# A change to a kernel

A Trainium2 kernel in raw Bass. Each change is traced through the code before it is run; then its result is given, and at the end why.

## The inputs

From the reference program:

~~~python
D_MODEL = 2048
BATCH = 1
SEQ = 512
DEPTH = 1
PLE_DIM = 256
ATT_HEADS = 16
ATT_HD = 64
ATT_W = ATT_HEADS * ATT_HD
ROT_DIM = ATT_HD // 4
ROPE_THETA = 500000.0
DILATION_CFG = ((128, 1), (512, 4), (2048, 16))
HG_HEADS = 8
HG_DK = 128
HG_DV = 128
HG_W = HG_HEADS * HG_DV
HG_F = HG_HEADS * HG_DK
HG_CHUNK = 64
MIX_W = ATT_W + HG_W
SPLITS = (ATT_W, ATT_W, ATT_W, ATT_W,
          HG_F, HG_F, HG_F, HG_W, HG_W)
IN_W = sum(SPLITS)
SPLIT_IDX = [int(i) for i in np.cumsum(SPLITS)[:-1]]
EPS = 1e-6
NEG = -1e30
DEPTH_2 = 2
HEAD_DIM = 128
RET_HEADS = 6
RET_W = RET_HEADS * HEAD_DIM
RET_CHUNK = 128
DIFF_HEADS = 4
DIFF_QK = HEAD_DIM // 2
DIFF_W = DIFF_HEADS * HEAD_DIM
Q_BLOCK = 128
LRU_W = 768
LRU_BLOCKS = 8
LRU_BW = LRU_W // LRU_BLOCKS
CONV_W = 4
LRU_C = 8.0
D_MIX = RET_W + DIFF_W + LRU_W
SPLIT_SIZES = (RET_W, RET_W, RET_W, RET_W,
               DIFF_W, DIFF_W, DIFF_W, DIFF_W,
               LRU_W, LRU_W)
D_IN = sum(SPLIT_SIZES)
def setup_inputs(seed=0):
    out = dict(first_inputs(seed))
    for name, value in second_inputs(seed + 1).items():
        if name != "x":
            out[name + "_2"] = value
    return out
def setup_inputs(seed=0):
    import zlib
    import numpy as np
    out = dict(_drawn_inputs(seed))
    spreads = {}
    factors = {'lb_fwd': 8.0,
     'lb_bwd': 8.0,
     'diff_lambda_k1_2': 2.853,
     'diff_subln_g_2': 3.597,
     'lru_ba_2': 64.0,
     'lru_bx_2': 63.673,
     'lru_conv_b_2': 3.939}
    for name, (base, spread) in spreads.items():
        noise = np.random.default_rng([zlib.crc32(name.encode()), seed]).standard_normal(out[name].shape)
        drawn = base * np.exp(spread * noise) if base else spread * noise
        out[name] = __import__('jax').numpy.asarray(drawn.astype(out[name].dtype))
    for name, factor in factors.items():
        out[name] = (out[name] * factor).astype(out[name].dtype)
    return out
~~~

## The kernel

This version passes the check below. Parts that the changes do not touch are left out, as marked.

~~~python
import math
from contextlib import ExitStack
import numpy as np
import concourse.bass as bass
from concourse import mybir
F32 = mybir.dt.float32
F32R = mybir.dt.float32r
U8 = mybir.dt.uint8
I32 = mybir.dt.int32
ACT = mybir.ActivationFunctionType
ALU = mybir.AluOpType
AX = mybir.AxisListType
P = 128
S = 512
D = 2048
KT = D // P
EPS = 1e-6
NEG = -1e30
ROWS = 36
# ... lines 20 to 26 stand in the diff
                 "gate_read", "sq_used")
ATT_W, ATT_HD = 1024, 64
HG_HEADS = 8
PAIRS = 8
LAYERS = 2
RET_HEADS, DIF_HEADS, LRU_TILES = 6, 4, 6
CHUNK_DECAY = [math.exp(128 * math.log1p(-2.0 ** (-5.0 - h))) for h in range(RET_HEADS)]
LRU_BW = 96
T_PP, T_HGG, T_HG, T_ATT, T_OUT, T_PG, T_L2 = 0, 2, 10, 42, 74, 90, 106
R_LX, R_RET, R_DIF, R_LG, R_OUT, PER_LAYER = 0, 6, 30, 46, 52, 68
NT = T_L2 + LAYERS * PER_LAYER
G_PRE, G_POST, G_PLE, G_HG, LBF, LBB = 0, 16, 32, 48, 49, 65
PAR1 = 81
G2_PRE, G2_POST, G2_SUB, CONV_W, CONV_B, BA, BX, LAM = 0, 16, 32, 33, 57, 63, 69, 75
# ... lines 41 to 54 left out
GROUPED = dict(scores={0: 0, 4: 1, 8: 2, 12: 3}, softmax={1: 0, 5: 1, 9: 2, 13: 3}, turn={4: 0, 8: 1, 12: 2},
               values={8: 0, 12: 1}, turn_late={0: 3}, values_late={0: 2, 4: 3}, last=4, back=6, out=5, dif_out=6, v_copy=4)
ATT_POINTS = dict(scores={0: 0, 4: 1, 8: 2, 12: 3}, softmax={1: 0, 5: 1, 9: 2, 13: 3})
LAST_PAIR = dict(scores={0: 0, 2: 1, 6: 2, 10: 3}, softmax={1: 0, 4: 1, 8: 2, 12: 3})
class Tile:
    def __init__(self, c, *terms):
        self.c, self.terms = c, terms
    def plus(self, n):
        return Tile(self.c + n, *self.terms)
    def times(self, k, add=0):
        v = self.c * k + add
        for m, i in self.terms:
            v = i * (m * k) + v
        return v
    def pair(self):
        v = self.c // 2
        for m, i in self.terms:
            v = i * (m // 2) + v
        return v
    @property
    def odd(self):
        return self.c % 2
def build(nc, wt, xT, pT, pos1, pos2, par1, par2, dlam, gw, cst, idn, masks, bias, dec, cmask, out):
    ctx = ExitStack()
    with ctx:
        sems = {}
        def sb(name, shape, dt=F32):
            return ctx.enter_context(nc.sbuf_tensor(name, shape, dt))
        def sem(name):
            if name not in sems:
                sems[name] = ctx.enter_context(nc.semaphore(name))
            return sems[name]
        tabs = nc.dram_tensor("rope_tables", [6, P, S], F32, kind="Internal").ap()
        e_dram = nc.dram_tensor("e_scratch", [KT, P, S], F32, kind="Internal").ap()
        RAW = sb("w_raw", [P, 2, KT * P])
        WH = sb("w_high", [P, KT, P], F32R)
        WL = sb("w_low", [P, KT, P], F32R)
        UH = sb("u_high", [P, KT, S], F32R)
        UL = sb("u_low", [P, KT, S], F32R)
        MIX = sb("mixed", [P, KT, S])
        W = sb("work", [P, ROWS, S])
        work_at = nc.sbuf_base - ROWS * S * 4
        XW = nc.alloc_sbuf_tensor_at("next_weights", [P, 16, S], F32R, offset=work_at + E_ROW * S * 4)
        XV = nc.alloc_sbuf_tensor_at("out_weights", [P, 8, S], F32R, offset=work_at + X_ROW * S * 4)
        MSK = sb("level_masks", [P, 8, P], U8)
        ONES = sb("ones", [P, P])
        IDN = sb("identity", [P, P])
        PR1 = sb("params_1", [P, PAR1])
        PR2 = sb("params_2", [P, LAYERS, PAR2])
        LB = sb("lower_bounds", [P, 4, 8])
        DL = sb("lambda_vectors", [P, LAYERS * 4, 64])
# ... lines 106 to 110 left out
        Z = [ctx.enter_context(nc.psum_tensor(f"z{i}", [P, S], F32)) for i in range(2)]
        SC = [ctx.enter_context(nc.psum_tensor(f"scores{i}", [P, S], F32)) for i in range(2)]
        TP = [ctx.enter_context(nc.psum_tensor(f"turned{i}", [P, S], F32)) for i in range(2)]
        OB = ctx.enter_context(nc.psum_tensor("o_bank", [P, S], F32))
        VB = ctx.enter_context(nc.psum_tensor("v_bank", [P, S], F32))
        def row(r, n=1):
            return W[:, r, :] if n == 1 else W[:, r:r + n, :]
        def view(r, off, dims):
            a = W[:]
            return bass.AP(a.tensor, r * S + off, [a.ap[0]] + dims)
        H = 0
        E = E_ROW
        SQ0, SQ1, ACC, RSTD = 32, 33, 34, 35
# ... lines 124 to 143 left out
        SPARE = {2: SC[0], 3: SC[1]}
        PG_BANK = {2: SC[0], 3: SC[1]}
        LX_BANK = {2: SC[0], 3: SC[1], 4: TP[0], 5: TP[1]}
        XHI, XLO = (0, 8), (4, 12)
        def four(r, buf=None):
            return (XW if buf is None else buf)[:, r, :].rearrange("p (k c) -> p k c", k=4)
        PH, PL = UL[:, 12:14, :], UL[:, 14:16, :]
        ROOT = TP[1]
        SPLIT_BANK, SUM_BANK, ROOTS = [TP[0], VB], SC[1], [TP[1], SC[1]]
# ... lines 153 to 159 stand in the diff
        def _(sp):
            def load(t):
                sp.dma_start(RAW[:, t.odd, :], wt[t.times(1)]).then_inc(sem("w_raw1" if t.odd else "w_raw0"), 16)
            for q in range(4):
                c = slice(q * 512, q * 512 + 512)
                sp.dma_start(RAW[:, 0, c], wt[0][:, c]).then_inc(sem(f"w_first{q}" if q < 3 else "w_raw0"), 16)
            for g in range(4):
                sp.dma_start(W[:, H + 4 * g:H + 4 * g + 4, :], xT[4 * g:4 * g + 4].rearrange("m p t -> p m t")
                             ).then_inc(sem(f"x{g}_loaded"), 16)
                if g == 0:
                    load(Tile(1))
            with sp.Fori(1, NT // 2) as g:
                for o in range(2):
                    t = Tile(o, (2, g))
                    sp.wait_ge(sem("l_ready"), t.times(4, -4))
# ... lines 175 to 181 stand in the diff
        def _(pool):
            for n, name in enumerate(REUSE_SIGNALS):
                pool.memset(PRIME[:, n:n + 1], 0.0).then_inc(sem(name), PRIMED)
            pool.memset(PRIME[:, len(REUSE_SIGNALS):], 0.0).then_inc(sem("tables_out"), 16)
            def low_parts(t):
                for q in range(4):
                    pool.wait_ge(sem("h_ready"), t.times(4, q + 1))
                    pool.tensor_tensor(
                        WL[:, 4 * q:4 * q + 4, :], RAW[:, t.odd, 512 * q:512 * q + 512].rearrange("p (k c) -> p k c", k=4),
                        WH[:, 4 * q:4 * q + 4, :].bitcast(F32), ALU.subtract).then_inc(sem("l_ready"), 1)
            def low_parts_apart(t, x, buf=None):
                for q in range(4):
                    pool.wait_ge(sem("h_ready"), t.times(4, q + 1))
# ... lines 195 to 208 stand in the diff
            low_parts_apart(Tile(T_OUT), 0, XV)
            low_parts(Tile(T_OUT + 1))
            with pool.Fori(T_OUT // 2 + 1, T_PG // 2) as i:
                for o in range(2):
                    low_parts(Tile(o, (2, i)))
            for first, count in ((T_PG, KT), (T_L2, PER_LAYER), (T_L2 + PER_LAYER, PER_LAYER)):
                for x in range(2):
                    low_parts_apart(Tile(first + x), x)
                middle = R_OUT // 2 if count == PER_LAYER else count // 2
                with pool.Fori(1, middle) as i:
                    for o in range(2):
                        low_parts(Tile(first + o, (2, i)))
                if middle < count // 2:
                    low_parts_apart(Tile(first + R_OUT), 0, XV)
                    low_parts(Tile(first + R_OUT + 1))
# ... lines 224 to 230 stand in the diff
                bank = Z[t.odd] if spare is None else spare
                if q == 0 and spare is None:
                    if t.c in (T_HGG, T_HGG + 1) and not t.terms:
                        pe.wait_ge(sem("e_out"), 16)
                    else:
                        pe.wait_ge(sem("z_free"), t.times(1, 1 - T_HGG - behind))
                pe.wait_ge(sem("l_ready"), t.times(4, q + 1))
                for k in range(4 * q, 4 * q + 4):
                    if gen is not None:
                        pe.wait_ge(sem("u_ready"), gen * 16 + k + 1)
                    for n, (w, u) in enumerate(((WH, UH), (WH, UL), (WL, UH))):
                        mm = pe.matmul(bank[:], w[:, k, :], u[:, k, :], start=(k == 0 and n == 0),
                                       stop=(k == KT - 1 and n == 2))
                mm.then_inc(sem("w_free"), 1)
            def three_tiles(t, gen, g, n, at):
                pe.wait_ge(sem("z_free"), t.times(1, -T_HGG - 1))
                for half, cols in enumerate(HALVES):
                    for q in range(4):
                        if half == 0:
                            pe.wait_ge(sem("l_ready"), t.times(4, 8 + q + 1))
                        for k in range(4 * q, 4 * q + 4):
# ... lines 252 to 258 left out
                            for x, bank in enumerate((Z[0], Z[1], SC[0])):
                                for i, (w, u) in enumerate(((hi, UH), (hi, UL), (lo, UH))):
                                    mm = pe.matmul(bank[:, cols], w[x], u[:, k, cols], start=(k == 0 and i == 0),
                                                   stop=(k == KT - 1 and i == 2))
                            if half == 0 and k == at:
                                sum_second_half(n)
                        if half == 1:
                            mm.then_inc(sem("w_free"), 3)
            def split_tile(t, n, g, at):
                pe.wait_ge(sem("z_free"), t.times(1, -1 - T_HGG))
                for half, cols in enumerate(HALVES):
                    for q in range(4):
                        if half == 0:
                            pe.wait_ge(sem("l_ready"), t.times(4, q + 1))
                        for k in range(4 * q, 4 * q + 4):
                            for i, (w, u) in enumerate(((WH, UH), (WH, UL), (WL, UH))):
                                mm = pe.matmul(SPLIT_BANK[half][:, cols], w[:, k, :], u[:, k, cols], start=(k == 0 and i == 0),
                                               stop=(k == KT - 1 and i == 2))
                        if half == 1:
                            mm.then_inc(sem("w_free"), 1)
                            if q == at:
                                sum_first_half(n, g)
                    if half == 0:
                        mm.then_inc(sem("z_half"), 1)
            def sum_first_half(n, g):
                c = HALVES[0]
                pe.wait_ge(sem("sq_used"), PRIMED + n + 15)
                pe.matmul(SUM_BANK[:, c], ONES[:], row(ACC)[:, c], start=True, stop=False)
                pe.wait_ge(sem("sq_half"), g + 1)
                pe.matmul(SUM_BANK[:, c], ONES[:], row(SQ1)[:, c], start=False, stop=True).then_inc(sem("sum_half"), 1)
            def sum_second_half(n):
                c = HALVES[1]
                pe.matmul(OB[:, c], ONES[:], row(ACC)[:, c], start=True, stop=False)
                pe.wait_ge(sem("sq_ready"), n + 16)
                pe.matmul(OB[:, c], ONES[:], row(SQ1)[:, c], start=False, stop=True).then_inc(sem("sq_used"), 1)
            def pair_step(t, k, gen, block=1):
                q = k // 4
                if k == 0:
                    pe.wait_ge(sem("z_free"), t.times(1, -T_HGG if block == 1 else -T_HGG - 1))
                if k % 4 == 0:
                    pe.wait_ge(sem("l_ready"), t.times(4, 4 + q + 1))
# ... lines 300 to 303 left out
                for x in range(2):
                    for n, (w, u) in enumerate(((hi, UH), (hi, UL), (lo, UH))):
                        mm = pe.matmul(FIRST[block][x][:], w[x], u[:, k, :], start=(k == 0 and n == 0),
                                       stop=(k == KT - 1 and n == 2))
                if k % 4 == 3:
                    mm.then_inc(sem("w_free"), 2)
            def two_tiles(t, gen):
                for k in range(KT):
                    pair_step(t, k, gen, 2)
            def third_tiles(t):
                for s in range(2):
                    for q in range(4):
                        quarter(t.plus(2 + s), q, spare=None if s else OUT_BANK)
# ... lines 317 to 327 stand in the diff
                    mm = pe.transpose(bank[:, c * P:(c + 1) * P], src[:, c * P:(c + 1) * P], IDN[:])
                mm.then_inc(sem(done), 1)
            def small_level(j, n, bank, slot):
                if n == 0:
                    pe.wait_ge(sem("qk_ready"), j * 4 + 1)
                else:
                    pe.wait_ge(sem("cf_ready"), j * ROUNDS + n)
                    pe.wait_ge(sem("cb_ready"), j * ROUNDS + n)
                for x in range(0, S, 32):
# ... lines 337 to 339 left out
                    mm = pe.matmul(bank[o:o + 32, at:at + 32], kk, qq, start=True, stop=True)
# ... lines 341 to 351 left out
            def hg_work(j, p):
                if p == 1:
                    turn_v(row(VT), (sem("z_free"), j * 4 + (T_HG + 4 - T_HGG)), "hv_turned")
                    for n in range(3):
                        mm = small_level(j, n, SC[0], n)
                    mm.then_inc(sem("lv_done"), 1)
                if p == 5:
                    pe.wait_ge(sem("cmp_free"), PRIMED + j * 2)
                    for n in range(3, 6):
                        small_level(j, n, SC[1], n - 3)
# ... lines 362 to 365 left out
                if p == 9:
# ... lines 367 to 369 left out
                    for c in range(3):
                        t, u = slice(c * P, (c + 1) * P), slice((c + 1) * P, (c + 2) * P)
                        pe.transpose(TP[0][:, t], row(KF)[:, t], IDN[:])
                        mm = pe.transpose(TP[1][:, t], row(KB)[:, u], IDN[:])
                    mm.then_inc(sem("hk_turned"), 1)
                if p == 10:
                    pe.wait_ge(sem("hk_ready"), j + 1)
                    pe.wait_ge(sem("cmp_free"), PRIMED + j * 2 + 2)
                    for c, (bank, at) in enumerate(((SC[0], 0), (SC[0], 2 * P), (SC[1], 0))):
                        d = 3 - c
                        pe.matmul(bank[:, at:at + P], row(KFT)[:, c * P:(c + 1) * P], row(HVN)[:, c * P:(c + 1) * P],
                                  start=True, stop=True)
                        mm = pe.matmul(bank[:, at + P:at + 2 * P], row(KBT)[:, (d - 1) * P:d * P], row(HVN)[:, d * P:(d + 1) * P],
# ... lines 383 to 396 left out
                if p == 14:
                    turn_v(row(HTMP), (sem("ho_scaled"), j + 1), "ho_turned", TP[1])
# ... lines 399 to 427 left out
            def ret_work(j, p, b):
# ... lines 429 to 432 left out
                    turn_v(row(VTA), (sem("z_free"), T_L2 + l * PER_LAYER + R_RET + 4 * h + 3 - T_HGG), "rv_turned")
# ... lines 434 to 461 left out
                if p == 8:
                    turn_v(row(NRO), (sem("ro_scaled"), j + 1), "ro_turned", TP[1])
# ... lines 464 to 495 left out
            def dif_turn_back(j):
                turn_v(row(NRO), (sem("do_scaled"), j + 1), "do_turned", TP[1])
# ... lines 498 to 535 left out
            for m in range(8):
                for q in range(4):
                    quarter(Tile(T_HGG + m), q, 0 if m == 0 else None, SPARE.get(m), 4 if m in (4, 5) else 2)
                if m == 2:
                    pe.wait_ge(sem("consts"), 16)
                    pe.wait_ge(sem("ones_set"), 1)
                    sum_rows(row(ACC), OB, (sem("sq_used"), PRIMED + 16), "ss_done")
# ... lines 543 to 547 left out
            with pe.Fori(2, PAIRS) as i:
# ... lines 549 to 552 left out
            with pe.Fori(2, KT // 2 - 1) as i:
                for s in range(2):
                    for q in range(4):
                        quarter(Tile(T_OUT + s, (2, i)), q)
            for q in range(4):
                quarter(Tile(T_OUT + 14), q)
            split_tile(Tile(T_OUT + 15), 16, 0, 0)
            three_tiles(Tile(T_PG), 2, 0, 16, 1)
            for m in range(3, 6):
                for q in range(4):
                    quarter(Tile(T_PG + m), q, None, PG_BANK.get(m), 4)
            with pe.Fori(3, KT // 2 - 1) as i:
                for s in range(2):
                    for q in range(4):
                        quarter(Tile(T_PG + s, (2, i)), q)
            for q in range(4):
                quarter(Tile(T_PG + 14), q)
            split_tile(Tile(T_PG + 15), 32, 1, 2)
            for l in range(LAYERS):
                three_tiles(Tile(T_L2 + l * PER_LAYER), l * 2 + 3, l + 1, 64 if l else 32, 1 if l else 4)
                for m in range(3, LRU_TILES):
                    for q in range(4):
                        quarter(Tile(T_L2 + R_LX + m, (PER_LAYER, l)), q, None, LX_BANK[m])
                        if m == 4 and q == 1:
                            sum_rows(row(ACC), OB, (sem("sq_used"), PRIMED + l * 32 + 64), "ss_done")
# ... lines 578 to 588 left out
                with pe.Fori(2, DIF_HEADS) as i:
# ... lines 590 to 593 left out
                last = l * DIF_HEADS + DIF_HEADS - 1
                for m in range(4, LRU_TILES):
                    for q in range(4):
                        quarter(Tile(T_L2 + R_LG + m, (PER_LAYER, l)), q)
                        if (m, q) == (4, 0):
                            dif_values(last, 2)
                            dif_turn(last, 3)
                        if (m, q) == (5, 0):
                            dif_values(last, 3)
                        if (m, q) == (5, 2):
                            dif_turn_back(last)
                two_tiles(Tile(T_L2 + R_OUT + l * PER_LAYER), l * 2 + 4)
                third_tiles(Tile(T_L2 + R_OUT + l * PER_LAYER))
                with pe.Fori(2, KT // 2 - 1) as i:
                    for s in range(2):
                        for q in range(4):
# ... lines 610 to 621 stand in the diff
                n = t.plus(1)
                act.wait_ge(sem("w_raw1" if n.odd else "w_raw0"), n.pair() * 16 + 16)
                act.wait_ge(sem("w_free"), t.times(4, q + 1) if taken is None else taken)
                act.activation(WH[:, 4 * q:4 * q + 4, :],
                               RAW[:, n.odd, 512 * q:512 * q + 512].rearrange("p (k c) -> p k c", k=4),
                               ACT.Copy).then_inc(sem("h_ready"), 1)
# ... lines 628 to 636 left out
            def inv_root(bank, dst, width, wait, done, out=None):
                act.wait_ge(*wait)
                act.activation(dst, bank[:], ACT.Ln, bias=CS[:, C_EPS:C_EPS + 1], scale=1.0 / width)
                act.drain()
                act.activation(dst if out is None else out, dst, ACT.Exp, scale=-0.5).then_inc(sem(done), 1)
            def sigmoid(r, done):
                act.activation(row(r), row(r), ACT.Exp, scale=-1.0)
                act.drain()
                act.activation(row(r), row(r), ACT.Ln, bias=ONES[:, 0:1])
                act.drain()
                act.activation(row(r), row(r), ACT.Exp, scale=-1.0).then_inc(sem(done), 1)
            def head_root(r, done):
                for c in range(4):
                    act.activation(row(r)[:, c * P:(c + 1) * P], OB[:, c * P:(c + 1) * P], ACT.Square, accum_out=HN[:, c:c + 1])
# ... lines 651 to 669 left out
            def hg_work(j, p):
# ... lines 671 to 674 left out
                if p == 1:
                    act.wait_ge(sem("hav_done"), PRIMED + j)
                    act.wait_ge(sem("hv_turned"), j + 1)
                    copy(row(HVN), TP[0][:], "hvn_ready")
# ... lines 679 to 681 left out
                if p == 9:
                    act.wait_ge(sem("hk_turned"), j + 1)
                    copy(row(KFT)[:, 0:3 * P], TP[0][:, 0:3 * P])
# ... lines 685 to 788 left out
            def root_half(half, wait, done):
                c = HALVES[half]
                act.wait_ge(*wait)
                act.activation(row(ACC)[:, c], (OB if half else SUM_BANK)[:, c], ACT.Ln, bias=CS[:, C_EPS:C_EPS + 1], scale=1.0 / D)
                act.drain()
                act.activation(ROOTS[half][:, c], row(ACC)[:, c], ACT.Exp, scale=-0.5).then_inc(sem(done), 1)
            def operand(t, g, new, second, scale=None, done=None):
                n = t.times(4)
                steps = {0: lambda: high(t.plus(1), 1, n - 2), 3: lambda: high(t.plus(1), 2, n - 1), 5: lambda: high(t.plus(1), 3, n)}
                for half, cols in enumerate(HALVES):
                    for m in range(KT):
                        if half:
                            act.wait_ge(sem("h_new"), m + 1 + new)
                        else:
                            act.wait_ge(sem("h_half"), g * 16 + m + 1)
                        act.activation(UH[:, m, cols], W[:, H + m, cols], ACT.Copy,
# ... lines 805 to 809 left out
                        if half and m in (7, 11, 13, 15):
# ... lines 811 to 813 left out
                            if q < 3:
                                high(t.plus(2), q, n + 3 + 3 * q)
            def squares(t, n):
                for m in range(KT):
                    act.wait_ge(sem("sq_used"), PRIMED + n + max(m - 1, 0))
                    act.activation(row(SQ0 + m % 2), row(H + m), ACT.Square).then_inc(sem("sq_ready"), 1)
                    if m % 4 == 3:
                        high(t, m // 4)
            def out_slots(t, n, gain, root, loads=(), last="next", pair=False, split=None):
                def one(tt, m, s, used, first=False, quarters=4, taken=None, bank=None):
                    for q in range(quarters):
                        if not first:
                            high(tt, q)
                    act.wait_ge(sem("w_free"), tt.times(4, 4) if taken is None else taken)
                    act.wait_ge(sem("sq_used"), PRIMED + used)
                    bank = Z[s] if bank is None else bank
                    act.activation(row(SQ0 + s), bank[:], ACT.Square).then_inc(sem("sq_ready"), 1)
                    copy(MIX[:, m, :], bank[:], "z_free", scale=gain[:, bass.ds(m, 1)])
                for s in range(2):
                    one(t.plus(s), s, s, n, s == 0 or pair, taken=t.times(4, 8) if pair else None, bank=FIRST[1 if n == 16 else 2][s])
                    if loads:
                        loads[s]()
                for s in range(2):
                    one(t.plus(2 + s), 2 + s, s, n + s + 1, bank=None if s else OUT_BANK)
                with act.Fori(2, KT // 2 - 1) as i:
                    for s in range(2):
                        one(Tile(t.c + s, *t.terms, (2, i)), i * 2 + s, s, i * 2 + n + s - 1)
                one(t.plus(14), 14, 0, n + 13)
                if last == "three":
# ... lines 843 to 859 stand in the diff
                act.activation(row(SQ1)[:, b], SPLIT_BANK[1][:, b], ACT.Square).then_inc(sem("sq_ready"), 1)
                copy(MIX[:, 15, b], SPLIT_BANK[1][:, b], "z_free", scale=gain[:, 15:16])
            def load_h(src, done):
                for g in range(4):
                    act.dma_start(W[:, H + 4 * g:H + 4 * g + 4, :], src[4 * g:4 * g + 4].rearrange("m p t -> p m t")
                                  ).then_inc(sem(done), 16)
# ... lines 866 to 882 left out
            for m in range(KT):
# ... lines 884 to 887 left out
                copy(row(E + m), Z[m % 2][:], "e_out")
                if m % 2:
                    high(Tile(m // 8), (m // 2) % 4)
                act.wait_ge(sem(f"x{m // 4}_loaded"), 16)
                copy(UH[:, m, :], row(H + m), "uh_ready", scale=PR1[:, G_PRE + m:G_PRE + m + 1])
            for l in range(LAYERS):
                act.dma_start(PR2[:, l, :], par2[l]).then_inc(sem("par_loaded"), 16)
# ... lines 895 to 897 left out
            act.dma_start(e_dram.rearrange("m p t -> p m t"), W[:, E:E + 16, :]).then_inc(sem("e_stored"), 16)
            act.wait_ge(sem("lb_diff"), 1)
            act.activation(SM[:, 16:32], SM[:, 0:16], ACT.Exp).then_inc(sem("lb_exp"), 1)
            for q in range(4):
                high(Tile(T_HGG), q)
            squares(Tile(T_HGG + 1), 0)
            for q in range(4):
                high(Tile(T_HGG + 2), q)
            inv_root(OB, row(RSTD), D, (sem("ss_done"), 1), "rstd_ready")
            def gate_exps(*tiles):
                for m in tiles:
                    gate_sigmoid(m)
            def next_weights(m):
                for q in range(4):
                    high(Tile(T_HGG + m), q)
# ... lines 913 to 938 left out
            act.dma_start(W[:, BIAS:BIAS + 4, :], bias).then_inc(sem("tab1_loaded"), 16)
# ... lines 940 to 974 left out
            operand(Tile(T_PG), 0, 0, {2: lambda: out_second(Tile(T_OUT), 16, PR1[:, G_POST:G_POST + 16]),
                                       4: lambda: root_half(1, (sem("sq_used"), PRIMED + 32), "root_ready")}, done=load_e)
            high(Tile(T_PG + 2), 3, 4 * T_PG + 12)
            def pg_evict(t, s, cnt, bank=None):
                act.wait_ge(sem("sq_used"), PRIMED + cnt)
                act.wait_ge(sem("w_free"), t.times(4, 4))
                act.activation(row(SQ0 + s), (Z[s] if bank is None else bank)[:], ACT.Exp, scale=-1.0).then_inc(sem("z_free"), 1)
            def pg_square(m, s, cnt):
                act.wait_ge(sem("pg_prod"), cnt)
                act.activation(row(SQ0 + s), MIX[:, m, :], ACT.Square).then_inc(sem("sq_ready"), 1)
# ... lines 985 to 1007 left out
            def pg_evict_half(half, wait, done):
                c = HALVES[half]
                act.wait_ge(*wait)
                act.activation(row(SQ1)[:, c], SPLIT_BANK[half][:, c], ACT.Exp, scale=-1.0).then_inc(sem(done), 1)
            def pg_square_half(half, wait, done):
                c = HALVES[half]
                act.wait_ge(*wait)
                act.activation(row(SQ1)[:, c], MIX[:, 15, c], ACT.Square).then_inc(sem(done), 1)
                act.drain()
                copy(MIX[:, 15, c], MIX[:, 15, c], scale=PR1[:, G_PLE + 15:G_PLE + 16])
            act.wait_ge(sem("sq_used"), PRIMED + 32 + 14)
# ... lines 1019 to 1021 left out
            root_half(0, (sem("sum_half"), 2), "root_half")
            for l in range(LAYERS):
                three = 4 * (T_L2 + l * PER_LAYER)
                if l:
                    second = {2: lambda: out_second(Tile(T_L2 + R_OUT), 64, PR2[:, 0, G2_POST:G2_POST + 16]),
                              4: lambda: root_half(1, (sem("sq_used"), PRIMED + 80), "root_ready")}
                else:
                    second = {1: lambda: pg_evict_half(1, (sem("w_free"), 4 * T_L2), "z_free"),
                              4: lambda: pg_square_half(1, (sem("pg_prod"), 16), "sq_ready"),
                              6: lambda: root_half(1, (sem("sq_used"), PRIMED + 48), "root_ready")}
                operand(Tile(T_L2 + l * PER_LAYER), l + 1, l * 16 + 16, second, PR2[:, l, G2_PRE:G2_PRE + 16])
                act.wait_ge(sem("h_new"), l * 16 + 32)
                for g in range(4):
                    act.dma_start(out[4 * g:4 * g + 4].rearrange("m p t -> p m t"), W[:, H + 4 * g:H + 4 * g + 4, :]
                                  ).then_inc(sem("h_stored"), 16)
                for m in range(KT):
                    act.wait_ge(sem("sq_used"), PRIMED + l * 32 + 48 + max(m - 1, 0))
                    act.activation(row(SQ0 + m % 2), row(H + m), ACT.Square).then_inc(sem("sq_ready"), 1)
# ... lines 1040 to 1043 left out
                act.wait_ge(sem("w_free"), three + 12)
# ... lines 1045 to 1047 left out
                for m in range(4, LRU_TILES):
                    for q in range(4):
                        high(Tile(T_L2 + R_LX + m, (PER_LAYER, l)), q)
                        if m == 4 and q == 2:
                            inv_root(OB, row(RSTD), D, (sem("ss_done"), l + 2), "rstd_ready")
                act.wait_ge(sem("h_stored"), l * 64 + 64)
# ... lines 1054 to 1056 left out
                act.dma_start(W[:, GW:GW + 3, :], gw[l].rearrange("p (r t) -> p r t", r=3)).then_inc(sem("gw_loaded"), 16)
# ... lines 1058 to 1070 left out
                with act.Fori(2, DIF_HEADS) as i:
# ... lines 1072 to 1075 left out
                last = l * DIF_HEADS + DIF_HEADS - 1
                t = Tile(T_L2 + R_OUT + l * PER_LAYER)
                for q in range(4):
                    high(t.plus(-2), q)
                    if q == 0:
                        dif_turned(last, 3)
# ... lines 1082 to 1084 left out
                for q in range(4):
                    high(t, q, t.times(4, q - 3))
# ... lines 1087 to 1090 left out
                    if q == 0:
                        dif_squares(last)
                    if q == 2:
                        act.wait_ge(sem("dif_done"), PRIMED + last + 1)
# ... lines 1095 to 1098 left out
                def next_output(q):
                    high(t.plus(1), q, t.times(4, 2 * q + 2))
                for q in range(3):
                    next_output(q)
                def behind_second():
                    next_output(3)
                    load_h(out, "h_loaded")
                    if l + 1 < LAYERS:
                        layer_params(l + 1)
# ... lines 1108 to 1119 stand in the diff
                value = value if isinstance(value, int) else v.to_reg(value)
                v.wait_ge(sem("ones_set"), 1)
                v.wait_ge(sem(name), value)
            def rstd_mul(t, dst, bank=None, taken=None):
                v.drain()
                v.wait_ge(sem("w_free"), t.times(4, 4) if taken is None else taken)
                v.tensor_tensor(dst, (Z[t.odd] if bank is None else bank)[:], row(RSTD), ALU.mult).then_inc(sem("z_free"), 1)
# ... lines 1127 to 1134 left out
            def gate_tile(t, n, dst, bank=None):
                rstd_mul(t, row(RW), bank)
# ... lines 1137 to 1140 left out
            def rotated(t, dst, cos, sin, half, scale):
                z = Z[t.odd]
                v.drain()
                v.wait_ge(sem("w_free"), t.times(4, 4))
# ... lines 1145 to 1150 left out
                i.then_inc(sem("z_free"), 1)
# ... lines 1152 to 1163 left out
            def scale_head(r, root, done):
                v.wait_ge(*root)
                n = HN[:, 4:8]
                v.tensor_tensor(row(r).rearrange("p (c e) -> p c e", c=4), OB[:].rearrange("p (c e) -> p c e", c=4),
                                bass.AP(n.tensor, n.offset, [n.ap[0], [1, 4], [0, P]]), ALU.mult).then_inc(sem(done), 1)
# ... lines 1169 to 1317 left out
            def ret_work(j, p, m=None):
# ... lines 1319 to 1334 left out
                if p == 8:
                    v.wait_ge(sem("ro_turned"), j + 1)
                    v.tensor_tensor(MIX[:, m, :], TP[1][:], MIX[:, m, :], ALU.mult).then_inc(sem("ret_done"), 1)
# ... lines 1338 to 1438 left out
            def sum_squares(n, last=True):
                def one(s, cnt, first=False):
                    v.wait_ge(sem("sq_ready"), cnt)
                    if first:
                        i = v.tensor_copy(row(ACC), row(SQ0))
                    else:
                        i = v.tensor_tensor(row(ACC), row(ACC), row(SQ0 + s), ALU.add)
                    i.then_inc(sem("sq_used"), 1)
                    v.drain()
# ... lines 1448 to 1455 left out
            def scale_tile(m):
                v.tensor_tensor(MIX[:, m, :], MIX[:, m, :], ROOT[:], ALU.mult).then_inc(sem("tile_scaled"), 1)
# ... lines 1458 to 1461 left out
            def add_tiles(m, k):
                v.drain()
                v.tensor_tensor(W[:, H + m:H + m + k, :], W[:, H + m:H + m + k, :], MIX[:, m:m + k, :],
                                ALU.add).then_inc(sem("h_new"), k)
            def new_operand(root, n, g, loaded, scale=None, between={}):
                wait_apart("root_half", g + 1)
                v.wait_ge(sem("x0_loaded"), 16)
                v.wait_ge(sem("h_loaded"), loaded)
                for half, cols in enumerate(HALVES):
                    if half:
                        wait_apart("root_ready", root)
                    lows = 0
                    for m, k in ((0, 1), (1, 1), (2, 2), (4, 2), (6, 2), (8, 2), (10, 2), (12, 2), (14, 2)):
# ... lines 1475 to 1479 left out
                        v.tensor_tensor(x, x, MIX[:, m:m + k, cols], ALU.add).then_inc(sem("h_new" if half else "h_half"), k)
# ... lines 1481 to 1487 left out
            def low_half(m, n, g, half, scale):
# ... lines 1489 to 1495 left out
                if scale is None:
                    v.tensor_tensor(UL[:, m, c], W[:, H + m, c], hi, ALU.subtract).then_inc(sem(done), 1)
# ... lines 1498 to 1500 left out
            def layer_params(l):
                v.wait_ge(sem("par_loaded"), 32 * LAYERS)
# ... lines 1503 to 1572 left out
            v.memset(ONES[:], 1.0).then_inc(sem("ones_set"), 1)
# ... lines 1574 to 1638 left out
                v.wait_ge(sem("z_free"), cnt)
# ... lines 1640 to 1642 left out
            def pg_sum(s, cnt, first=False):
                v.wait_ge(sem("sq_ready"), cnt)
# ... lines 1645 to 1648 left out
                i.then_inc(sem("sq_used"), 1)
# ... lines 1650 to 1663 left out
            def pg_last_half(half, wait, done):
                c = HALVES[half]
                v.wait_ge(*wait)
                s = row(SQ1)[:, c]
# ... lines 1668 to 1673 left out
            for l in range(LAYERS):
                new_operand(l + 2, l * 32 + 48, l + 1, l * 64 + 64, PR2[:, l, G2_PRE:G2_PRE + 16],
                            {} if l else {2: lambda: pg_last_half(1, (sem("z_free"), T_PG + 16 - T_HGG), "pg_prod")})
# ... lines 1677 to 1702 left out
                with v.Fori(2, DIF_HEADS) as i:
# ... lines 1704 to 1716 left out
                v.wait_ge(sem("gexp"), gl + 16)
                v.tensor_tensor(row(RW), row(RW), row(TM), ALU.mult)
                v.drain()
                v.tensor_tensor(MIX[:, 15, :], MIX[:, 15, :], row(RW), ALU.mult).then_inc(sem("lru_done"), 1)
                low(l * 32 + 64, MIX[:], a=12)
                if l + 1 < LAYERS:
# ... lines 1723 to 1742 stand in the diff
def cols(v):
    return v.reshape(-1, P).T
def constants():
    inv1 = np.power(np.float32(500000.0), -np.arange(0, 16, 2, dtype=np.float32) / np.float32(16))
    invr = (1.0 / (np.float32(10000.0) ** np.linspace(0, 1, 64, dtype=np.float32))).astype(np.float32)
    invd = (1.0 / (np.float32(10000.0) ** (np.arange(0, 64, 2, dtype=np.float32) / np.float32(64)))).astype(np.float32)
# ... lines 1749 to 1755 left out
    for l in range(LAYERS):
# ... lines 1757 to 1765 left out
    count = np.zeros((S, S))
    for w, dil in ((128, 1), (512, 4), (2048, 16)):
        half = (w // 2) // dil
        count += (d % dil == 0) & (np.abs(d) // dil <= half)
    bias = np.where(count > 0, np.log(np.maximum(count, 1)), NEG).astype(np.float32)
# ... lines 1771 to 1780 left out
def layout(i):
    w1 = tiles(i["w_in"][0])
# ... lines 1783 to 1787 left out
    pp = i["w_pp"][0].reshape(2, P, 2, 8, P).transpose(2, 1, 3, 0, 4).reshape(2, P, KT * P)
    parts = [pp, w1[order1], tiles(np.concatenate([i["w_out"][0][ATT_W:], i["w_out"][0][:ATT_W]])), tiles(i["w_pg"][0])]
    for l in range(LAYERS):
        w2 = tiles(i["w_in_2"][l])
        o2 = list(range(40, 46)) + [6 * n + j for j in range(6) for n in range(4)] + \
            [24 + 4 * n + j for j in range(4) for n in range(4)] + list(range(46, 52))
        parts += [w2[o2], tiles(i["w_out_2"][l])]
    wt = np.concatenate([x.reshape(-1, P, KT * P) for x in parts])
    par1 = np.concatenate([cols(i["g_pre"][0]), cols(i["g_post"][0]), cols(i["g_ple"][0]), cols(i["g_hg"][0])] +
                          [cols(i[n][r]) for n in ("lb_fwd", "lb_bwd") for r in range(2)], 1)
    par2, gws = [], []
    for l in range(LAYERS):
        cw = i["lru_conv_w_2"][l].reshape(4, LRU_TILES, P).transpose(2, 1, 0).reshape(P, 24)
        par2.append(np.concatenate([cols(i["pre_norm_g_2"][l]), cols(i["post_norm_g_2"][l]), cols(i["diff_subln_g_2"][l]), cw] +
                                   [cols(i[n][l]) for n in ("lru_conv_b_2", "lru_ba_2", "lru_bx_2", "lru_lambda_2")], 1))
        both = []
# ... lines 1804 to 1832 left out
~~~

## The check

Each version is built for the chip and then run in the instruction-level simulator with its race detector on. The run must end, and the outputs must be finite and agree with the reference within bounds. A version can fail by a data race, a semaphore race, a deadlock, NaN or inf, wrong values, a read of memory that it has not written, or a refusal by the build. The simulator fills memory that was never written with NaN and refuses most reads of bytes that still belong to an earlier tile.

## Change 1, to the kernel above

~~~diff
--- before.py
+++ after.py
@@ -20,7 +20,7 @@
 E_ROW = 16
 X_ROW = 14
 PRIMED = 1
-POOL_LAST = 10
+POOL_PAIRS = 5
 GATE_MIN = -42.0
 REUSE_SIGNALS = ("hav_done", "hg_done", "cmp_free", "dia_free", "att_done", "sm_done", "p_ready", "av_done",
                  "ra_ready", "ret_done", "dpte", "dsm_done", "dif_done", "dpt_done", "dav_done", "rav_done", "scan_done",
@@ -153,7 +153,7 @@
         HALVES = [slice(0, S // 2), slice(S // 2, S)]
         OUT_BANK = SC[0]
         FIRST = {1: [Z[0], Z[1]], 2: [Z[0], VB]}
-        LAST = [SC[0], SC[1], TP[0], OB, Z[0], Z[1]]
+        LAST = [SC[0], Z[0], Z[1]]
         ATT_BANKS = [TP[0], TP[1], OB, VB]
         block = ctx.enter_context(nc.Block())
         @block.sync
@@ -175,7 +175,7 @@
                     load(t)
             for o in range(2):
                 sp.wait_ge(sem(f"w_raw{o}"), 16 * (NT // 2))
-            for count, a, b in ((2, 10, 12), (4, 12, 14), (5, 14, 15), (6, 15, 16)):
+            for count, a, b in ((2, 10, 12), (4, 12, 14), (6, 14, 16)):
                 sp.wait_ge(sem("h_last"), count)
                 sp.dma_start(out[a:b].rearrange("m p t -> p m t"), W[:, H + a:H + b, :]).then_inc(sem("last_stored"), 16)
         @block.gpsimd
@@ -195,14 +195,16 @@
                     pool.tensor_tensor(
                         four(XLO[x] + q, buf), RAW[:, t.odd, 512 * q:512 * q + 512].rearrange("p (k c) -> p k c", k=4),
                         four(XHI[x] + q, buf).bitcast(F32), ALU.subtract).then_inc(sem("l_ready"), 1)
-            def add_residual(tiles):
+            def add_residual(pairs):
                 pool.wait_ge(sem("x0_loaded"), 16)
                 pool.wait_ge(sem("h_loaded"), LAYERS * 64 + 64)
-                with pool.Fori(0, tiles // 2) as i:
-                    for s in range(2):
-                        pool.wait_ge(sem("tile_scaled"), i * 2 + s + 1)
-                        m = i * 2 + s
-                        pool.tensor_tensor(W[:, m, :], W[:, m, :], MIX[:, m, :], ALU.add).then_inc(sem("h_new"), 1)
+                for half, cols in enumerate(HALVES):
+                    for n in range(pairs):
+                        pool.wait_ge(sem("pair_scaled"), half * pairs + n + 1)
+                        x = W[:, H + 2 * n:H + 2 * n + 2, cols]
+                        i = pool.tensor_tensor(x, x, MIX[:, 2 * n:2 * n + 2, cols], ALU.add)
+                        if half:
+                            i.then_inc(sem("h_new"), 2)
             with pool.Fori(0, T_OUT // 2) as i:
                 for o in range(2):
                     low_parts(Tile(o, (2, i)))
@@ -224,7 +226,7 @@
                     with pool.Fori(middle + 1, count // 2) as i:
                         for o in range(2):
                             low_parts(Tile(first + o, (2, i)))
-            add_residual(POOL_LAST)
+            add_residual(POOL_PAIRS)
         @block.tensor
         def _(pe):
             def quarter(t, q, gen=None, spare=None, behind=2):
@@ -317,11 +319,6 @@
             def sum_rows(src, bank, wait, done):
                 pe.wait_ge(*wait)
                 pe.matmul(bank[:], ONES[:], src, start=True, stop=True).then_inc(sem(done), 1)
-            def sum_rows_last(n):
-                pe.wait_ge(sem("sq_used"), PRIMED + n + 15)
-                pe.matmul(OB[:], ONES[:], row(ACC), start=True, stop=False)
-                pe.wait_ge(sem("sq_ready"), n + 16)
-                pe.matmul(OB[:], ONES[:], row(SQ1), start=False, stop=True).then_inc(sem("sq_used"), 1)
             def turn_v(src, wait, done, bank=TP[0]):
                 pe.wait_ge(*wait)
                 for c in range(4):
@@ -610,12 +607,8 @@
                             quarter(Tile(T_L2 + R_OUT + l * PER_LAYER + s, (2, i)), q)
                 for q in range(4):
                     quarter(Tile(T_L2 + R_OUT + l * PER_LAYER + 14), q)
-                if l + 1 < LAYERS:
-                    split_tile(Tile(T_L2 + R_OUT + l * PER_LAYER + 15), l * 32 + 64, l + 2, 0)
-                else:
-                    for q in range(4):
-                        quarter(Tile(T_L2 + R_OUT + l * PER_LAYER + 15), q)
-                    sum_rows_last(l * 32 + 64)
+                split_tile(Tile(T_L2 + R_OUT + l * PER_LAYER + 15), l * 32 + 64, l + 2, 0)
+            sum_second_half(LAYERS * 32 + 32)
         @block.scalar
         def _(act):
             def high(t, q, taken=None):
@@ -843,17 +836,15 @@
                     for x in range(2):
                         for q in range(4):
                             high_apart(t.plus(16 + x), q, x)
-                if last == "three":
+                if split is not None:
                     a = HALVES[0]
                     act.wait_ge(sem("z_half"), split + 1)
                     act.wait_ge(sem("sq_used"), PRIMED + n + 14)
                     act.activation(row(SQ1)[:, a], SPLIT_BANK[0][:, a], ACT.Square).then_inc(sem("sq_half"), 1)
                     copy(MIX[:, 15, a], SPLIT_BANK[0][:, a], scale=gain[:, 15:16])
-                    high(t.plus(17), 0, t.times(4, 61))
+                    if last == "three":
+                        high(t.plus(17), 0, t.times(4, 61))
                     root_half(0, (sem("sum_half"), split + 1), "root_half")
-                else:
-                    one(t.plus(15), 15, 1, n + 14, quarters=0)
-                    inv_root(OB, row(ACC), D, (sem("sq_used"), PRIMED + n + 16), root, ROOT[:])
             def out_second(t, n, gain):
                 b = HALVES[1]
                 act.wait_ge(sem("w_free"), t.times(4, 64))
@@ -1108,12 +1099,14 @@
                 out_slots(Tile(T_L2 + R_OUT, (PER_LAYER, l)), l * 32 + 64, PR2[:, l, G2_POST:G2_POST + 16], "root_ready",
                           loads=(lambda: act.wait_ge(sem("h_stored"), l * 64 + 64), behind_second),
                           last="three" if l + 1 < LAYERS else "none", pair=True, split=l + 2)
-            n = LAYERS * 16 + 16
-            for a, b in ((0, 2), (2, 4), (4, 6), (6, 8), (8, 9), (9, 10)):
-                act.wait_ge(sem("h_new"), n + b)
-                act.dma_start(out[a:b].rearrange("m p t -> p m t"), W[:, H + a:H + b, :]).then_inc(sem("h_stored"), 16)
-            act.wait_ge(sem("h_stored"), LAYERS * 64 + 96)
-            act.wait_ge(sem("last_stored"), 64)
+            n = LAYERS * 32 + 32
+            out_second(Tile(T_L2 + R_OUT + (LAYERS - 1) * PER_LAYER), n, PR2[:, LAYERS - 1, G2_POST:G2_POST + 16])
+            root_half(1, (sem("sq_used"), PRIMED + n + 16), "root_ready")
+            for a in range(0, 2 * POOL_PAIRS, 2):
+                act.wait_ge(sem("h_new"), LAYERS * 16 + 16 + a + 2)
+                act.dma_start(out[a:a + 2].rearrange("m p t -> p m t"), W[:, H + a:H + a + 2, :]).then_inc(sem("h_stored"), 16)
+            act.wait_ge(sem("h_stored"), LAYERS * 64 + 16 * POOL_PAIRS)
+            act.wait_ge(sem("last_stored"), 48)
         @block.vector
         def _(v):
             def wait_apart(name, value):
@@ -1723,20 +1716,32 @@
                     layer_params(l + 1)
                 sum_squares(l * 32 + 64, last=False)
                 v.drain()
-            wait_apart("root_ready", LAYERS + 2)
+            def scaled_pair(n, half, bank=None):
+                c = HALVES[half]
+                x = MIX[:, 2 * n:2 * n + 2, c]
+                b = ROOTS[half][:, c]
+                b = bass.AP(b.tensor, b.offset, [b.ap[0], [0, 2], [1, S // 2]])
+                if bank is None:
+                    v.tensor_tensor(x, x, b, ALU.mult).then_inc(sem("pair_scaled"), 1)
+                else:
+                    v.tensor_tensor(bank[:].rearrange("p (m t) -> p m t", m=2), x, b, ALU.mult)
             v.wait_ge(sem("h_loaded"), LAYERS * 64 + 64)
-            for m in range(4):
-                scale_tile(m)
-            for m, upto in ((10, 7), (12, 10), (14, 10)):
-                for o in range(2):
-                    v.tensor_tensor(LAST[m + o - POOL_LAST][:], MIX[:, m + o, :], ROOT[:], ALU.mult)
-                v.drain()
-                for o in range(2):
-                    v.tensor_tensor(W[:, m + o, :], W[:, m + o, :], LAST[m + o - POOL_LAST][:],
-                                    ALU.add).then_inc(sem("h_last"), 1)
-                if m < 14:
-                    for n in range(upto - 3, upto):
-                        scale_tile(n)
+            for half, cols in enumerate(HALVES):
+                if half:
+                    wait_apart("root_ready", LAYERS + 2)
+                else:
+                    wait_apart("root_half", LAYERS + 2)
+                scaled_pair(0, half)
+                scaled_pair(1, half)
+                for n in range(POOL_PAIRS, KT // 2):
+                    bank = LAST[n - POOL_PAIRS]
+                    scaled_pair(n, half, bank)
+                    v.drain()
+                    x = W[:, H + 2 * n:H + 2 * n + 2, cols]
+                    i = v.tensor_tensor(x, x, bank[:].rearrange("p (m t) -> p m t", m=2), ALU.add)
+                    if half:
+                        i.then_inc(sem("h_last"), 2)
+                    scaled_pair(n - POOL_PAIRS + 2, half)
 def tiles(w):
     r, c = w.shape
     return w.reshape(r // P, P, c // P, P).transpose(2, 1, 0, 3)
~~~

### Trace

1. Hunks in order.
- `POOL_LAST = 10` becomes `POOL_PAIRS = 5`.
- `LAST` shrinks from six banks to `[SC[0], Z[0], Z[1]]`.
- SP stores become (2,10,12), (4,12,14), (6,14,16) on `h_last`.
- `add_residual` works on pairs of tiles by column half, waits on the new semaphore `pair_scaled`, and adds 2 to `h_new` in the second half only.
- `sum_rows_last` is removed.
- PE runs `split_tile` for both layers, then `sum_second_half(96)`. This touches TP[0], VB, SC[1], OB, `z_half`, `sum_half`, `sq_used` and `w_free`.
- `out_slots` takes the split branch whenever `split is not None`; the old else branch goes.
- The ACT tail gains `out_second` and `root_half(1, ...)`, five pair stores, and final waits of 208 and 48.
- The DVE tail gains `scaled_pair` and a loop over halves.

2. PE, last tile of layer 1. T_L2 = 106, PER_LAYER = 68 and R_OUT = 52, so the output tiles are 226 to 241 and NT = 242. The call is `split_tile(Tile(241), 96, 3, 0)`. Its entry wait is `z_free` ≥ 241-1-2 = 238, one below the 239 tiles 2..240, so tile 14 may still be held in Z[0]. The split tile writes TP[0] and VB only. VB held tile 1 of this block (`FIRST[2]`), which is long evicted. TP[0] last served the dif work, before the output projection. No bank conflict with the ACT read of Z[0].

3. Handshake on half 0. PE raises `z_half` for the fourth time (g = 0, 1, 2, 3). ACT waits for `split + 1` = 4, and `split=l + 2` was already passed for l = 1. ACT first runs `one(t.plus(14), ...)`, whose `high` calls convert tile 15's weights and whose `w_free` wait of 4·241 comes from tile 14's quarters. Then `sq_used` ≥ PRIMED+110 is reached by DVE, and ACT squares into SQ1 half 0 and raises `sq_half` to 4. PE in half 1, q = 0, waits for `sq_used` ≥ PRIMED+111, which is the 15 sums of the unchanged `sum_squares(96, last=False)`, and `sq_half` ≥ 4. It then raises `sum_half` to 4, and ACT's `root_half(0, (sum_half, 4))` goes. No cycle.

4. Handshake on half 1. `out_second(Tile(226), 96, ...)` waits for `w_free` ≥ 4·226+64 = 968 = 4·242. Split_tile adds its four in half 1, so PE reaches it without needing ACT again. The square raises `sq_ready` to 112, replacing the one increment of the removed `one(t.plus(15), ...)`. PE's `sum_second_half(96)` waits for 96+16 = 112 and raises `sq_used` to PRIMED+112. `root_half(1, ...)` waits for exactly that. Its first matmul has no wait, but PE already waited for all 15 ACC sums in `sum_first_half`. Does ACT's Ln into ACC half 0 disturb the read of ACC half 1? The columns are disjoint, and ACC half 1 is overwritten only after `sq_used` comes from the last OB matmul. Ordered.

5. Root counters. `root_half` is raised in the T_OUT block, after PG, in layer 0 and in layer 1, four in all; DVE waits for LAYERS+2 = 4. `root_ready` is raised in `operand(T_PG)`, in the two layer operands and in the tail, also four, against a wait for 4. Each has ACT alone as producer.

6. Does the removal of the else branch break another caller? The old `last == "three"` branch already evaluated `split + 1`, so every "three" caller passes an integer. The `high(t.plus(17), ...)` stays guarded, so layer 1 does not reach for tile 243.

7. MIX row 15. Half 0 is written by `copy(MIX[:, 15, a], ...)` with no increment. Is it visible to DVE at `root_half`? `root_half` has `act.drain()` after its Ln and only then the signalling Exp, so the copy has finished. The half 1 copy precedes the second `root_half` and its drain likewise. The same drains cover ACT's reads of Z[0], Z[1] and SC[0] before DVE overwrites them as `LAST`.

8. PSUM traffic while DVE runs half 0. DVE reads TP[1] (`ROOTS[0]`) and writes SC[0], Z[0], Z[1]. Meanwhile PE writes VB and then OB, and ACT reads VB and OB and writes SC[1] columns 256..511. No bank is common. In half 1 DVE reads SC[1], after `root_ready`; ACT then only issues DMAs. PE's write of SC[1] half 0 ended before `sum_half`, and ACT's Ln waited for it.

9. Operands. In `scaled_pair`, x is SBUF [P,2,256] and b is PSUM with [0,2],[1,256]; the output is SBUF or a fp32 bank of 2·256 = 512 values, 2 KiB, one bank. The add takes W from SBUF and one PSUM input. The Trainium skill's PSUM page allows a VectorE instruction at most one PSUM tensor input, and each has one. GpSimd touches only W and MIX, both SBUF. Every operand starts at partition 0.

10. DVE loop by hand, half 0: `pair_scaled` 1, 2 for pairs 0, 1. n = 5: SC[0] product, drain, add to rows 10..11, then pair 2 (count 3). n = 6: Z[0], rows 12..13, pair 3 (4). n = 7: Z[1], rows 14..15, pair 4 (5). Half 1 repeats to 10, with `h_last` 2, 4, 6. The product-to-add dependency has a drain each time, and rewriting SC[0] in half 1 comes after several drains. Pairs 5..7 are never scaled in place, and pairs 0..4 are scaled once per half on disjoint columns.

11. Pool by hand: half 0 waits for 1..5, half 1 for 5+n+1 = 6..10, matching the order 0,1,2,3,4. `h_new` stands at 48 after three 16-tile updates; then 50, 52, 54, 56, 58. ACT waits for 48+a+2 with a = 0..8: the same numbers. Each pair waits for its own scaled product, so MIX is not read early, and `h_loaded` ≥ 192 precedes every W access on Pool and on DVE.

12. Half 0 adds carry no increment. Could a store see half 0 unfinished? On Pool, the half 1 add of a pair follows its half 0 add by five instructions. The skill's PSUM page calls the GpSimd queue strict FIFO, and its GPSIMD page has each core finish its share of N before N+1, with completion only when all eight are done and writes have drained. So completion of the later add implies the earlier one. Its warning concerns reads of partitions that another core wrote; these adds stay in their own partitions. On DVE, drains lie between the two halves.

13. Stores. SP's counts 2, 4, 6 match `h_last`, and 3·16 = 48 meets `last_stored`. `h_stored` reaches 128+80 = 208, the value waited for. Rows 0..9 and 10..15 cover all 16 tiles once. The earlier reads of `out` completed at `h_loaded` 192.

14. Names. `tile_scaled` is left only in an unused helper; no printed live wait uses it. `sum_second_half` and `out_second` are defined in their engine functions before the calls. `LAST` and `POOL_PAIRS` are module- or build-level names defined before use. SBUF does not grow.

15. Weighing. Every new wait has a matching count, the banks are disjoint, and the dependent PSUM products are drained. The riskiest new access is the store of whole rows after an increment from the half 1 add alone, closed by in-order completion on Pool and by `v.drain()` on DVE. The next is SC[1], shared by the half 0 sum and the half 1 root, closed by the `sum_half` and `root_ready` waits. The remaining doubt is how the race detector treats Pool's unsignalled adds, and unseen lines of `root_half`'s neighbours. The forecast is a pass.

Verdict before the run: it passes the check (chance of passing: 86 in 100).

### Result

The version passed the check. It also gave the right result on a Trainium2 chip.

## Why change 1 passed

A near version failed with a data race:

~~~text
PsumBankConflict: PSUM bank conflict (core 0): DVE WRITE(z0) and the earlier Activation READ(z0) both use PSUM bank 0, partitions 0-31, and nothing orders them: the earlier instruction is Activation instruction #2344 and engine DVE is only synchronized with Activation instructions through #2343.
Prior Instruction I-16670 : ACT Activation out=[dt.float32@mixed_set+7168:[[8192, 128], [1, 512]]] in=[dt.float32@z0_set:[[512, 128], [1, 512]], 0, dt.float32@params_2_set+111:[[162, 128], [1, 1]], 0] func=ActivationFunctionType.Copy  update:S[z_free]++1
[cut]
~~~

From that version to this one:

~~~diff
--- before.py
+++ after.py
@@ -1731,5 +1731,5 @@
                     wait_apart("root_ready", LAYERS + 2)
                 else:
-                    wait_apart("root_half", LAYERS + 1)
+                    wait_apart("root_half", LAYERS + 2)
                 scaled_pair(0, half)
                 scaled_pair(1, half)
~~~

The riskiest place was the moment when DVE starts reusing PSUM banks through `LAST = [SC[0], Z[0], Z[1]]`. `wait_apart("root_half", LAYERS + 2)` keeps it right.

Four `root_half(0, ...)` calls raise that semaphore: the `T_OUT` block, the PG block, then layers 0 and 1. Only the value 4 means that the last block's evictions of Z[0], Z[1] and SC[0] lie behind ACT. In ACT order, `one(t.plus(14), 14, 0, n + 13)` copies `Z[0]` to MIX. The split square and copy follow, and then `root_half`, whose `act.drain()` stands before the signalling Exp.

The near version waited for `LAYERS + 1` = 3, a value already reached by layer 0's root. Its message names an ACT Copy from z0 to `mixed_set+7168`. 7168 / 512 = 14, so this is tile 14, with DVE synchronized one ACT instruction short, at #2343. That is likely the square before the copy, seen through `sq_ready`. DVE then wrote z0, likely the `LAST[1]` product.

The deciding rule comes from the PSUM skill page and the message: two engines must not use one bank and quadrant unordered. That this wait must count the newest root comes from the code.

This version passed in the simulator and gave the right result on the chip. The near version on a chip: not run.

The trace in hindsight. Step 5 decided it: it counts four `root_half` raises against a wait for 4. Step 7 adds that the drain "cover[s] ACT's reads of Z[0], Z[1] and SC[0]"; for tile 14's read of Z[0], that is what the near version lost. Step 15 ranked the Pool store as riskiest and did not name this wait, though steps 5 and 7 had closed it. Step 6 names the wrong tile: `high` converts the tile after its argument, so `high(t.plus(17), ...)` in layer 1 would reach for tile 244, not 243. For `tile_scaled`, step 14 rests on the printed lines alone; step 15 left open the lines near `root_half` and the detector's view of Pool's unsignalled adds. The pass settles that the detector accepts those adds, and the chip run gave the right result.

To carry over. When a cumulative semaphore also releases PSUM banks for reuse by another engine, count every earlier increment by hand and check that the wait needs the one that covers the last read of the banks to be reused; here one less is met by the previous round and lets the write meet an unfinished read.
